# A change to a kernel

A Trainium2 kernel in raw Bass. Each change is traced through the code before it is run; then its result is given, and at the end why.

## The inputs

From the reference program:

~~~python
D_MODEL = 1024
BATCH = 1
SEQ = 512
DEPTH = 2
DEC_BATCH = 8
DEC_SEQ = 4
PAST_LEN = 512
PAGE_SIZE = 128
N_MIXERS = 2
N_ATTN_LAYERS = (DEPTH + 1) // 2
N_REC_LAYERS = DEPTH // 2
N_HEADS = 16
HEAD_DIM = D_MODEL // N_HEADS
KV_GROUPS = 2
HEADS_PER_GROUP = N_HEADS // KV_GROUPS
CMP_BLOCK = 32
CMP_STRIDE = 16
CMP_HIDDEN = 256
SEL_BLOCK = 64
SEL_TOPK = 16
WINDOW = 512
Q_BLOCK = 64
NSA_Q_COLS = N_HEADS * HEAD_DIM
NSA_KV_COLS = 6 * KV_GROUPS * HEAD_DIM
NSA_IN_COLS = NSA_Q_COLS + NSA_KV_COLS + 3 * N_HEADS
ATTN_SCALE = HEAD_DIM ** -0.5
FORCE_SCORE = 1e6
NEG_INF = -1e30
D_RNN = D_MODEL
RG_BLOCKS = 4
RG_BLOCK_DIM = D_RNN // RG_BLOCKS
RG_CONV = 4
RG_C = 8.0
D_FF = 3 * D_MODEL
FFN_CONV = 3
D_PLE = 256
ALPHA = (2 * DEPTH) ** 0.25
BETA = (8 * DEPTH) ** -0.25
LN_EPS = 1e-5
kernel_name = 'nsa_rglru_convffn_hybrid_step'
~~~

The reference program's inputs, by name, type and shape:

~~~text
x_prompt: float32 [1, 512, 1024]
x_sample: float32 [8, 4, 1024]
cache_nsa_kv: float32 [1, 40, 128, 4, 2, 64]
cache_nsa_win: float32 [1, 8, 512, 2, 2, 64]
state_rglru_h: float32 [1, 8, 1024]
state_rglru_conv: float32 [1, 8, 3, 1024]
state_ffn_conv: float32 [2, 8, 2, 6144]
page_table: int32 [8, 4]
p_prompt: float32 [2, 1, 512, 256]
p_sample: float32 [2, 8, 4, 256]
nsa_w_in: float32 [1, 1024, 1840]
nsa_w_out: float32 [1, 1024, 1024]
nsa_cmp_pe: float32 [1, 2, 32, 64]
nsa_cmp_w1: float32 [1, 2, 32, 64, 256]
nsa_cmp_b1: float32 [1, 2, 256]
nsa_cmp_w2: float32 [1, 2, 256, 64]
rg_w_in: float32 [1, 1024, 2048]
rg_conv_w: float32 [1, 4, 1024]
rg_conv_b: float32 [1, 1024]
rg_gate_a_w: float32 [1, 4, 256, 256]
rg_gate_a_b: float32 [1, 1024]
rg_gate_x_w: float32 [1, 4, 256, 256]
rg_gate_x_b: float32 [1, 1024]
rg_lambda: float32 [1, 1024]
rg_w_out: float32 [1, 1024, 1024]
ffn_w_up: float32 [2, 1024, 6144]
ffn_conv_w: float32 [2, 3, 6144]
ffn_conv_b: float32 [2, 6144]
ffn_w_down: float32 [2, 3072, 1024]
ln_mix_g: float32 [2, 1024]
ln_mix_b: float32 [2, 1024]
ln_ffn_g: float32 [2, 1024]
ln_ffn_b: float32 [2, 1024]
ple_w_proj: float32 [2, 256, 1024]
ple_w_gate: float32 [2, 1024, 1024]
~~~

## The kernel

This version passes the check below. Parts that the changes do not touch are left out, as marked.

~~~python
from contextlib import ExitStack
import numpy as np
import concourse.bass as bass
from concourse import mybir
F32 = mybir.dt.float32
F32R = mybir.dt.float32r
BF16 = mybir.dt.bfloat16
I32 = mybir.dt.int32
ALU = mybir.AluOpType
ACT = mybir.ActivationFunctionType
AX_X = mybir.AxisListType.X
P = 128
D = 1024
KT = D // P
SEQ = 512
NB, NS = 8, 4
# ... lines 17 to 21 left out
HD = 64
NJ = 8
# ... lines 24 to 31 left out
CH = KT * P
# ... lines 33 to 65 left out
C0, O0, TAKER, LAST_USER, USED_UP = plan()
N_CHUNKS = len(LAST_USER)
RAWS, SLOTS, AHEAD = 2, 4, 3
# ... lines 69 to 83 left out
def build(nc, a, outs):
    ctx = ExitStack()
    with ctx:
        def sb(name, cols, dt=F32, parts=P):
            return ctx.enter_context(nc.sbuf_tensor(name, [parts, cols], dt))
        def sem(name):
            return ctx.enter_context(nc.semaphore(name))
# ... lines 91 to 95 left out
        GH, GL = sb("GH", OPW, F32R), sb("GL", OPW, F32R)
# ... lines 97 to 99 left out
        X = sb("X", KT * TOK)
        PAR = sb("PAR", NPAR)
        IDENT, ONES = sb("IDENT", P), sb("ONES", P)
        DIAG, DMASK = sb("DIAG", P, F32R), sb("DMASK", P, F32R)
        CMASK = sb("CMASK", 4 * 32)
        SMASK = sb("SMASK", 8)
        SMALL = sb("SMALL", 512)
# ... lines 107 to 109 left out
        ARENA_AT = nc.sbuf_base
# ... lines 111 to 113 left out
        PS = ctx.enter_context(nc.psum_tensor("PS", [P, 8, 512], F32))
# ... lines 115 to 122 left out
        (CACHE, VM, KS, QS, KC, GT, GS, _, KT4, KR, XPR, VH_), at = carve(0, sizes)
        (W2, AT, HS, HPR, GTC), _ = carve(at, [256, 578, 1024, 128, TOK])
# ... lines 125 to 128 left out
        SC, ZERO = KT4[:, 0:512], SMALL[:, 499:500]
        VCZ = over("VCZ", ARENA_AT, at_kt4 + 512, 512)
        KCD = over("KCD", ARENA_AT, at_kcz, 128).rearrange("p (x g c) -> p x g c", x=2, g=2)
        (PB,), _ = carve(at, [2048])
        QF = X[:, 0:NJ * SEQ].rearrange("p (j t) -> p j t", j=NJ)
        QS2 = [t[:, 0:NJ * SEQ].rearrange("p (j t) -> p j t", j=NJ) for t in (GH, GL)]
# ... lines 135 to 171 left out
        def cached(op, b, gg):
            at = op[:, :].rearrange("p (m c) -> p m c", m=8)[:, :, gg * 256 + 32 * b:gg * 256 + 32 * b + 32]
            return at.rearrange("p m (n c) -> p n m c", n=PAGES)
# ... lines 175 to 182 left out
        phase_end = sem("phase_end")
# ... lines 184 to 187 left out
        w2_landed, st_landed, p_landed = sem("w2_landed"), sem("st_landed"), sem("p_landed")
        consts_ready = sem("consts_ready")
        in_hi, in_lo = sem("in_hi"), sem("in_lo")
# ... lines 191 to 196 stand in the diff
        win_landed = sem("win_landed")
        hid_sum, hid_ready, w2_done, w2_took = sem("hid_sum"), sem("hid_ready"), sem("w2_done"), sem("w2_took")
        tr_done, tr_took = sem("tr_done"), sem("tr_took")
        out_dma, gate_dma = sem("out_dma"), sem("gate_dma")
        sc_done, sc_masked, pc_ready = sem("sc_done"), sem("sc_masked"), sem("pc_ready")
        s_done, negmax_ready, p_ready = sem("s_done"), sem("negmax_ready"), sem("p_ready")
        c_ready = sem("c_ready")
        pt_done, pt_act, pt_dve, pv_done = sem("pt_done"), sem("pt_act"), sem("pt_dve"), sem("pv_done")
# ... lines 205 to 233 left out
        CMP_BLOCKS = (0, 3, 1, 2)
# ... lines 235 to 238 left out
        FIRST_BLOCK, CMP_BLOCK_AT = [], {}
# ... lines 240 to 263 left out
        def side_by_side(dst, u, r):
            at = dst[:, :, 0:unit(u)[0] + 1, (u % 4) * P:(u % 4 + 1) * P]
# ... lines 266 to 283 left out
        def maxima(v):
            at = 208 + 24 * (v % 2)
# ... lines 286 to 289 left out
            def did(self, ins):
                self.n += 1
                ins.then_inc(self.s, 1)
            def sync(self):
                self.eng.wait_ge(self.s, self.n)
        def wait_taken(eng, o, t=None):
            who, n = taken(o)
            if t is None:
                eng.wait_ge(act_took if who == "act" else dve_took, n)
            elif who == "act":
                eng.wait_ge(act_took, 16 * t + n)
            else:
                eng.wait_ge(dve_took, 8 * t + n)
# ... lines 303 to 306 left out
        def at_phase(eng, n):
            eng.wait_ge(phase_end, 3 * n)
            if n == 1:
                eng.wait_ge(tr_done, 2)
            elif n == 2:
                eng.wait_ge(ot_done, 2)
            elif n == 3:
                eng.wait_ge(tile_done, O0["rec"])
# ... lines 315 to 321 left out
        def split_lo(dve, c, t=None):
            s = c % SLOTS
            dve.wait_ge(hi_ready, dyn(c + 1, t, 24))
            nc.vector.tensor_tensor(LO[:, s * CH:(s + 1) * CH], RAW[:, (c % RAWS) * CH:(c % RAWS + 1) * CH],
                                    HI[:, s * CH:(s + 1) * CH].bitcast(F32), ALU.subtract).then_inc(lo_ready, 1)
# ... lines 327 to 367 left out
        def _(pool):
# ... lines 369 to 402 left out
            pool.dma_start(W2, a["cmp_w2"]).then_inc(w2_landed, 16)
            g.memset(SMALL[:, 1:2], EPS).then_inc(consts_ready, 1)
# ... lines 405 to 414 left out
            pool.dma_start(outs["ks"], KS).then_inc(out_dma, 16)
            pool.wait_ge(act_took, 7)
            gsc = a["gate_scratch"]
            with nc.allow_non_contiguous_dma(reason="48 gates per sampled token, 4 bytes each"):
                for h in range(2):
                    for bs in range(4 * NS):
                        rows = gsc[h].rearrange("(b j s) r -> b s j r", b=4, j=NJ)[bs // NS, bs % NS]
                        pool.dma_start(rows, GTC[0:48, h * HALF + HP + bs:h * HALF + HP + bs + 1]).then_inc(gate_dma, 16)
# ... lines 423 to 439 left out
            g.memset(SMALL[:, 501:502], 0.0).then_inc(phase_end, 1)
            pool.dma_start(outs["win_old"], a["win_copy"]).then_inc(out_dma, 16)
            P4 = PB.rearrange("p (u r k) -> p u r k", u=2, r=2)
            for u in range(64):
# ... lines 444 to 446 left out
                for r in range(2):
                    pr = P4[:, u % 2, r, 0:w]
                    c = 160 + 2 * (u % 2) + r
                    g0 = 48 * i + 3 * (2 * j + gg) + 1 + r
                    g.tensor_scalar(pr, pr, SMALL[:, c:c + 1], GT[:, g0:g0 + 1], ALU.mult, ALU.mult).then_inc(ps_ready, 1)
# ... lines 452 to 455 left out
            g.memset(SMALL[:, 502:503], 0.0).then_inc(phase_end, 1)
            def tail(layer, ph):
# ... lines 458 to 463 left out
                for t in range(3):
                    for n in range(16):
# ... lines 466 to 472 left out
                        g.tensor_copy(es[:, :, 0:2], ST[:, 128 * t + 16 * f:128 * t + 16 * f + 16]
                                      .rearrange("p (b c) -> p b c", b=NB)).then_inc(old_in, 1)
# ... lines 475 to 489 left out
            g.memset(SMALL[:, 503:504], 0.0).then_inc(phase_end, 1)
# ... lines 491 to 494 left out
            g.memset(SMALL[:, 504:505], 0.0).then_inc(phase_end, 1)
# ... lines 496 to 500 left out
        def _(act):
# ... lines 502 to 529 left out
            for n in range(15):
# ... lines 531 to 537 left out
                elif n < 6:
                    at = {2: 0, 3: 2, 4: 1, 5: 3}[n] * SEQ
# ... lines 540 to 543 left out
                else:
# ... lines 545 to 547 left out
                    chain.did(s.activation(QF[:, j, :].rearrange("p (h t) -> p h t", h=2), o[:, :, 0:HP], ACT.Copy,
                                           scale=SCALE))
                    qs = QS.rearrange("p (h b j s) -> p h b j s", h=2, b=4, j=NJ)
                    s.activation(qs[:, :, :, j, :], o[:, :, HP:HALF].rearrange("p h (b s) -> p h b s", b=4),
                                 ACT.Copy, scale=SCALE).then_inc(act_took, 1)
                if n < 6:
                    s.activation(KS[:, n * 32:(n + 1) * 32].rearrange("p (h t) -> p h t", h=2), o[:, :, HP:HALF],
                                 ACT.Copy).then_inc(act_took, 1)
                splits.after(n)
                if n == 6:
                    act.wait_ge(cmp_landed, 16 * NB * PAGES)
                    cmp_hi(0, GH)
                if n == 9:
                    act.wait_ge(shift_landed, 128)
                    act.wait_ge(par_landed, 32)
# ... lines 563 to 568 stand in the diff
                b = 2 * (o % 2)
                if n % 2 == 0:
                    act.wait_ge(tile_done, o + 1)
                    if n:
# ... lines 573 to 575 left out
                else:
                    act.wait_ge(hid_sum, n // 2 + 1)
                    bt = SMALL[:, 8 + n // 2:9 + n // 2]
                    hs = HS[:, hh * 512:(hh + 1) * 512].rearrange("p (r c) -> p r c", c=32)[:, :, 0:NC]
                    hp = HPR[:, hh * 64:(hh + 1) * 64].rearrange("p (r c) -> p r c", c=32)[:, :, 0:NC]
                    chain.did(s.activation(hs, hs, ACT.Gelu_apprx_tanh, bias=bt))
# ... lines 582 to 587 stand in the diff
                        for x in range(2):
                            chain.did(s.activation(KCD[64 * x:64 * x + 64, 0, gg, :], PS[64 * gg:64 * gg + 64, 5, 0:32],
                                                   ACT.Copy))
# ... lines 591 to 596 stand in the diff
                    for gg in range(2):
# ... lines 598 to 633 stand in the diff
                                       bias=SMALL[:, 16 + c:17 + c], accum_out=SMALL[:, 64 + c:65 + c])
                    if r == 0:
                        chain.did(ins)
                ins.then_inc(p_ready, 1)
            def cmp_exp(c):
                act.wait_ge(sc_masked, c + 1)
                s.activation(SC, SC, ACT.Exp).then_inc(pc_ready, 1)
            def cmp_hi_part(c):
                m = CMP_BLOCK_AT[c]
                act.wait_ge(pt_done, m + 1)
                s.activation(PCH[c % 2], PS[:, 4 + m % 2, :], ACT.Copy).then_inc(pt_act, 1)
            def out_hi(n):
# ... lines 646 to 653 stand in the diff
                    out_hi(n - 2)
                for m, r in blocks_of(u):
                    act.wait_ge(pt_done, m + 1)
# ... lines 657 to 665 left out
            def sample_exps(v):
# ... lines 667 to 669 left out
                act.wait_ge(pt_done, blocks_done(62 + v) if v < 2 else transposed(u - 1))
# ... lines 671 to 677 left out
            def sample_copy(v):
                act.wait_ge(pt_done, transposed(65 + v))
# ... lines 680 to 682 left out
            def sample_out_hi(hb):
                act.wait_ge(ot_done, hb + 1)
                xo = XH3[:, :, hb * HALF + HP:(hb + 1) * HALF].rearrange("p j (b s) -> p b j s", b=4)
                s.activation(xo, sample_out(hb).rearrange("p (b j s) -> p b j s", b=4, j=NJ), ACT.Copy).then_inc(ot_hi, 1)
# ... lines 687 to 702 left out
            s.activation(SMALL[:, 509:510], SMALL[:, 1:2], ACT.Copy).then_inc(phase_end, 1)
# ... lines 704 to 831 left out
            s.activation(SMALL[:, 509:510], SMALL[:, 1:2], ACT.Copy).then_inc(phase_end, 1)
# ... lines 833 to 880 left out
            s.activation(SMALL[:, 509:510], SMALL[:, 1:2], ACT.Copy).then_inc(phase_end, 1)
# ... lines 882 to 884 left out
        def _(dve):
# ... lines 886 to 888 left out
            def sub_lo(dst, full, hi, s):
                return v.tensor_tensor(dst, full, hi.bitcast(F32), ALU.subtract).then_inc(s, 1)
# ... lines 891 to 909 left out
            def cmp_lo_prompt(kv, hi, dst, piece):
                dve.wait_ge(cs_hi, piece + 1)
                view = lambda t: t[:, :].rearrange("p (m c) -> p m c", m=8)[:, :, 512:OPR]
                for gg in range(2):
                    cols = slice(gg * 32, gg * 32 + 32)
                    chain.did(v.tensor_tensor(view(dst)[:, :, cols],
                                              XPR[:, kv * 512 + gg * 256:kv * 512 + gg * 256 + 256]
                                              .rearrange("p (m c) -> p m c", m=8),
                                              view(hi)[:, :, cols].bitcast(F32), ALU.subtract))
                v.tensor_tensor(view(dst)[:, :, 64:66], par("pe", kv * 16, 16).rearrange("p (m c) -> p m c", m=8),
                                view(hi)[:, :, 64:66].bitcast(F32), ALU.subtract).then_inc(cs_lo, 1)
# ... lines 921 to 930 left out
            dve.wait_ge(consts_ready, 1)
            chain.did(v.memset(HS[:, :], 0.0))
            chain.did(v.memset(HPR[:, :], 0.0))
            chain.sync()
# ... lines 935 to 943 stand in the diff
                b = 2 * (o % 2)
                if n % 2:
                    dve.wait_ge(tile_done, o + 1)
# ... lines 947 to 953 stand in the diff
                                              rows(PS[:, b, 0:CUT])[:, :, 1:32], ALU.add))
                    chain.did(v.tensor_tensor(rows(HS[:, hh * 512 + CUT:(hh + 1) * 512])[:, :, 0:NC],
                                              rows(AT[:, CUT:512])[:, :, 0:NC],
                                              rows(PS[:, b + 1, 0:512 - CUT])[:, :, 1:32], ALU.add))
                    chain.did(v.tensor_tensor(rows(HPR[:, hh * 64:(hh + 1) * 64])[:, :, 0:NC],
                                              rows(AT[:, 512:576])[:, :, 0:NC],
                                              rows(PS[:, b + 1, 512 - CUT:576 - CUT])[:, :, 1:32], ALU.add))
                    bt = SMALL[:, 8 + n // 2:9 + n // 2]
                    chain.did(v.tensor_tensor(bt, AT[:, 576:577], PS[:, b + 1, 577 - CUT:578 - CUT], ALU.add))
                    chain.sync()
                    v.tensor_tensor(bt, bt, par("cmp_b1", n // 2), ALU.add).then_inc(hid_sum, 1)
                    dve.wait_ge(hid_sum, n // 2 + 1)
# ... lines 966 to 971 stand in the diff
                        for x in range(2):
                            v.tensor_tensor(KCD[64 * x:64 * x + 64, 1, gg, :], PS[rows, 5, 0:32],
                                            KCD[rows, 0, gg, :].bitcast(F32), ALU.subtract).then_inc(qk_lo, 1)
                    dve.wait_ge(tr_took, 1)
# ... lines 976 to 1003 stand in the diff
                v.tensor_reduce(nm, scores_of(u), AX_X, ALU.max, negate=True)\
                    .then_inc(negmax_ready, 1)
            def one_over_sum(u):
# ... lines 1007 to 1025 stand in the diff
                sm = SMALL[:, 192:208]
                chain.did(v.tensor_reduce(sm, sc3, AX_X, ALU.add))
                chain.sync()
                chain.did(v.reciprocal(sm, sm))
# ... lines 1030 to 1033 left out
                v.tensor_tensor(sc3, sc3, sm.unsqueeze(2).to_broadcast([P, 16, 32]), ALU.mult).then_inc(pc_scaled, 1)
            def cmp_lo_part(c):
                m = CMP_BLOCK_AT[c]
                dve.wait_ge(pt_act, m + 1)
                for jq in range(2):
                    cols = slice(256 * jq, 256 * jq + 256)
                    ins = v.tensor_tensor(PCL[c % 2][jq], PS[:, 4 + m % 2, cols], PCH[c % 2][:, cols].bitcast(F32),
                                          ALU.subtract)
                    if jq == 0:
                        chain.did(ins)
                ins.then_inc(pt_dve, 1)
# ... lines 1045 to 1055 stand in the diff
                if u % 4 == 0 and n >= 2:
                    out_lo(n - 2)
                if u < 62:
                    neg_max(u + 2)
# ... lines 1060 to 1066 left out
                if u in CMP_MASK_AT:
                    cmp_mask(CMP_MASK_AT[u])
# ... lines 1069 to 1075 left out
            def sample_max(x):
# ... lines 1077 to 1080 left out
                if x >= 2:
                    dve.wait_ge(pt_done, transposed(u - 1))
# ... lines 1083 to 1095 left out
            def sample_copy(x):
                dve.wait_ge(pt_done, transposed(65 + x))
# ... lines 1098 to 1111 left out
            def sample_sum(x):
# ... lines 1113 to 1122 left out
                v.tensor_tensor(os, os, o3[:, 2, :], ALU.add).then_inc(o_ready, 1)
# ... lines 1124 to 1150 left out
            v.memset(SMALL[:, 6:7], 0.0).then_inc(phase_end, 1)
            at_phase(dve, 2)
            dve.wait_ge(x_back, 16)
            def residual(o, k, scale):
                dve.wait_ge(tile_done, o + 1)
                dve.wait_ge(dve_took, taken(o)[1] - 1)
                v.scalar_tensor_tensor(out=halves(X3[:, k, :]), in0=halves(X3[:, k, :]), scalar=scale,
                                       in1=banks(o), op0=ALU.mult, op1=ALU.add).then_inc(dve_took, 1)
            def param_columns(layer):
                bh, bl = OPERANDS[1 - layer][0:2]
                for i, name in enumerate(("ln_mg", "ln_mb")):
# ... lines 1162 to 1165 left out
                    v.tensor_tensor(col(bl), src, col(bh).bitcast(F32), ALU.subtract).then_inc(gb_ready, 1)
            def centred(idx, o0, scale, layer=None):
                def residual_sum(_):
                    v.tensor_tensor(XS2, X3[:, 0, :], X3[:, 1, :], ALU.add).then_inc(xs_ready, 1)
                def centre(k):
# ... lines 1171 to 1173 left out
                    v.tensor_tensor(X3[:, k, :], X3[:, k, :], MP, ALU.subtract).then_inc(d_ready, 1)
# ... lines 1175 to 1178 left out
                def total(k):
# ... lines 1180 to 1185 left out
                    v.tensor_tensor(XSUM_, X3[:, 0, :] if k == 1 else XSUM_, X3[:, k, :], ALU.add).then_inc(xs_ready, 1)
                def lo(k):
                    if layer is not None:
                        hi, lo = (with_params(t)[:, k, :, 0:HALF] for t in OPERANDS[1 - layer][0:2])
                        dve.wait_ge(dg_hi, KT * layer + k + 1)
                        v.scalar_tensor_tensor(out=lo, in0=halves(X3[:, k, :]), scalar=par(f"ln_mg{layer}", k),
                                               in1=hi.bitcast(F32), op0=ALU.mult, op1=ALU.subtract).then_inc(dg_lo, 1)
                def pair(p):
                    dve.wait_ge(sq_ready, 8 * idx + 2 * p + 2)
                    v.tensor_tensor(SQ8[2 * p], SQ8[2 * p], SQ8[2 * p + 1], ALU.add).then_inc(pair_ready, 1)
# ... lines 1196 to 1201 left out
                for k in range(KT):
                    if k < FUSED:
                        residual(o0 + k, k, scale)
                    else:
                        dve.wait_ge(tile_done, o0 + k + 1)
                        chain.sync()
                        v.tensor_tensor(halves(X3[:, k, :]), halves(X3[:, k, :]), banks(o0 + k), ALU.add).then_inc(dve_took, 1)
# ... lines 1209 to 1223 left out
            def variance(idx):
                dve.wait_ge(delta_ready, 2 * idx + 2)
                dve.wait_ge(var_done, 4 * idx + 4)
                v.scalar_tensor_tensor(out=halves(LT[:, 0:TOK]), in0=PS[:, 6:8, 0:HALF], scalar=EPS, in1=halves(XSUM_),
                                       op0=ALU.add, op1=ALU.subtract).then_inc(v_ready, 1)
# ... lines 1229 to 1242 left out
            def lo_part(k, outh, outl, sem_h, h0, sem_l, idx, bias):
                dve.wait_ge(sem_h, h0 + k + 1)
                dve.wait_ge(n_ready, 8 * idx + k + 1)
                v.scalar_tensor_tensor(out=outl[:, k, :], in0=X3[:, k, :], scalar=bias, in1=outh[:, k, :].bitcast(F32),
                                       op0=ALU.add, op1=ALU.subtract).then_inc(sem_l, 1)
            def seqs(ap):
                return ap[:, SEQ + 2:U].rearrange("p (h b c) -> p h b c", h=2, b=4)[:, :, :, 0:4]
            def tail(layer):
# ... lines 1251 to 1301 left out
                def taps(m):
# ... lines 1303 to 1309 left out
                    v.scalar_tensor_tensor(out=cv, in0=e[:, 2:2 + UO], scalar=CWS[:, 4 * (n % 4) + 2:4 * (n % 4) + 3],
                                           in1=cv, op0=ALU.mult, op1=ALU.add).then_inc(ext_free, 1)
# ... lines 1312 to 1372 left out
                for k in range(KT):
# ... lines 1374 to 1378 left out
                    v.scalar_tensor_tensor(out=X3[:, k, :], in0=X3[:, k, :], scalar=par(f"ln_fb{layer}", k), in1=PP3[:, k, :],
                                           op0=ALU.add, op1=ALU.add).then_inc(y_ready, 1)
# ... lines 1381 to 1387 left out
            v.memset(SMALL[:, 6:7], 0.0).then_inc(phase_end, 1)
# ... lines 1389 to 1427 left out
            for n in range(8):
# ... lines 1429 to 1446 left out
                for h in range(2):
                    rows = RCV[:, SEQ + 3 + 28 * h:SEQ + 31 + 28 * h].rearrange("p (b c) -> p b c", b=4)[:, :, 0:4]
# ... lines 1449 to 1472 left out
            for n in range(8):
# ... lines 1474 to 1479 left out
                v.tensor_tensor_scan(REC3[:, n, HALF:HALF + HP], RR3[:, n, HALF:HALF + HP], VV3[:, n, HALF:HALF + HP],
                                     REC3[:, n, HP - 1:HP], ALU.mult, ALU.add).then_inc(h_ready, 1)
# ... lines 1482 to 1506 left out
            v.memset(SMALL[:, 6:7], 0.0).then_inc(phase_end, 1)
            at_phase(dve, 4)
            dve.wait_ge(tile_done, O0["gbr"] + 8)
# ... lines 1510 to 1513 left out
        def _(pe):
            mm, tr = nc.tensor.matmul, nc.tensor.transpose
            def wt(ring, c, k):
                at = (c % SLOTS) * CH + k * P
                return ring[:, at:at + P]
            def chunk_ready(c, t=None):
                pe.wait_ge(lo_ready, dyn(c + 1, t, 24))
            def tile(o, c, ks, xh, xl, x0, rows=P, t=None, each=None, width=HALF):
# ... lines 1522 to 1525 left out
                for n, k in enumerate(ks):
                    if each:
                        each(n)
                    for w, parts in ((wt(HI, c, k), (xh, xl)), (wt(LO, c, k), (xh,))):
                        for x in parts:
                            for h in range(2):
                                first = n == 0 and w is not None and x is xh and parts[-1] is xl
                                last = n == len(ks) - 1 and len(parts) == 1
                                ins = mm(PS[0:rows, b + h, 0:width], w[:, 0:rows], cols(x, x0 + n, h), start=first, stop=last)
                ins.then_inc(tile_done, 1)
# ... lines 1536 to 1541 stand in the diff
                h_, l_ = ((GH, GL), (XH, XL))[kv]
                b = 2 * (o % 2)
                pe.wait_ge(cs_lo, 2 * kv + 2)
                chunk_ready(c)
                wait_taken(pe, o - 2)
                for m in range(8):
                    for w, parts in ((wt(HI, c, m), (h_, l_)), (wt(LO, c, m), (h_,))):
                        for x in parts:
                            first, last = m == 0 and x is h_ and len(parts) == 2, m == 7 and len(parts) == 1
                            mm(PS[:, b, 0:CUT], w, x[:, m * OPR:m * OPR + CUT], start=first, stop=last)
                            ins = mm(PS[:, b + 1, 0:OPR - CUT], w, x[:, m * OPR + CUT:(m + 1) * OPR],
                                     start=first, stop=last)
                ins.then_inc(tile_done, 1)
                if n == 3:
                    pe.wait_ge(hid_ready, 2)
                    pe.wait_ge(w2_landed, 16)
                    for gg in range(2):
                        for hh in range(2):
                            mm(PS[64 * gg:64 * gg + 64, 4, 0:256], W2[:, hh * 64:hh * 64 + 64],
                               HS[:, hh * 512 + gg * 256:hh * 512 + gg * 256 + 256], start=hh == 0, stop=hh == 1)
                    for gg in range(2):
                        for hh in range(2):
                            ins = mm(PS[64 * gg:64 * gg + 64, 5, 0:32], W2[:, hh * 64:hh * 64 + 64],
                                     HPR[:, hh * 64 + gg * 32:hh * 64 + gg * 32 + 32], start=hh == 0, stop=hh == 1)
                    ins.then_inc(w2_done, 1)
                    pe.wait_ge(consts_ready, 1)
                    for i in range(4):
                        c0 = (i // 2) * HALF + P * (i % 2)
                        tr(PS[:, 5, 64 + 48 * i:112 + 48 * i], GTC[0:48, c0:c0 + P], IDENT[0:48, 0:48])
                    for r in range(2):
                        for kt in range(4):
# ... lines 1573 to 1603 stand in the diff
                w = P * (i + 1)
                q = QS2[gg][:, j, i * P:(i + 1) * P]
                at = scores_of(u)
                if u >= 2:
                    pe.wait_ge(p_ready, u - 1)
                for r in (slice(0, 2),) if narrow(u) else (0, 1):
                    k4 = lambda t: t[:, gg, :].rearrange("p (r k) -> p r k", r=2)[:, r, 0:w]
                    mask = DMASK[:, :].unsqueeze(1).to_broadcast([P, 2, P]) if narrow(u) else DMASK[:, :]
                    mm(at[:, r, :], q, k4(KKH), start=True, stop=False)
                    mm(at[:, r, :], q, k4(KKL), start=False, stop=False)
                    ins = mm(at[:, r, w - P:w], DIAG[:, :], mask, start=False, stop=True)
                ins.then_inc(s_done, 1)
            def trans(u, r, m):
                for x, rr in enumerate((0, 1) if r is None else (r,)):
                    kts = unit(u)[0] + 1
                    for kt in range(kts):
# ... lines 1620 to 1633 stand in the diff
                pe.wait_ge(pt_dve, m - 1)
                for n in range(4):
                    ins = tr(PS[:, 4 + m % 2, n * P:(n + 1) * P], SC[:, n * P:(n + 1) * P], IDENT[:, :])
# ... lines 1637 to 1642 stand in the diff
                if n in (6, 7):
                    pe.wait_ge(sc_masked, n - 3)
                jq = group(n)[1] // 4
                at = PS[:, 6 + n % 2, :].rearrange("p (b e t) -> p b e t", b=2, e=2)
                hi, lo = PCH[c % 2][:, 256 * jq:256 * jq + 256], PCL[c % 2][jq]
                for e in range(2):
                    for m, (v0, pc) in enumerate(((0, hi), (256, hi), (0, lo))):
                        mm(at[:, :, e, :], VCZ[:, v0 + P * e:v0 + P * e + P],
                           pc.rearrange("p (b t) -> p b t", b=2), start=m == 0 and e == 0, stop=False)
            def values(n, quarter):
                at = PS[:, 6 + n % 2, :]
# ... lines 1654 to 1657 left out
                for x in range(lo, hi):
                    r, kt = blocks[x]
                    vs = slice(r * SEQ + kt * P, r * SEQ + kt * P + P)
                    for m, (vv, pt) in enumerate(((VH, PTSH[n % 2]), (VL, PTSH[n % 2]), (VH, PTSL[n % 2]))):
                        ins = mm(at, vv[:, vs], pt[:, r, kt, :], start=False, stop=x == len(blocks) - 1 and m == 2)
# ... lines 1663 to 1676 left out
            def other_scores(x):
                hb, gg = x // 2, x % 2
                rows = slice(64 * gg, 64 * gg + 64)
# ... lines 1680 to 1683 left out
                for r in range(2):
                    for bb in range(4):
                        at = (2 + 2 * r) * 32 + 4 * (4 * hb + bb)
# ... lines 1687 to 1689 left out
            def sample_trans(x):
# ... lines 1691 to 1694 left out
                for r in range(2):
                    for kt in range(4):
                        tr(PS[:, 4 + r, kt * P:(kt + 1) * P], P4[:, u % 2, r, kt * P:(kt + 1) * P], IDENT[:, :])
                for r in range(3):
                    ins = tr(probs_t()[:, r, :], PMS2[x % 2][:, P * r:P * r + 96], IDENT[:, :])
                ins.then_inc(pt_done, 1)
            def sample_values(x):
# ... lines 1702 to 1707 left out
                seqs = [(slice(32 * bb, 32 * bb + 32), slice((4 * hb + bb) * P + gg * HD, (4 * hb + bb) * P + gg * HD + HD))
                        for bb in range(4)]
                for r in range(3):
                    for out, cols in seqs:
                        ins = mm(cached_sums(x)[out, r, :], ptm[0:96, r, out], VM[0:96, cols], start=True, stop=r == 0)
                    if r:
                        for n in range(PAGES):
                            for bb, (out, cols) in enumerate(seqs):
                                ins = mm(cached_sums(x)[out, r, :], PT2[x % 2][:, r - 1, n * P + 32 * bb:n * P + 32 * bb + 32],
                                         kept(hb, r - 1)[:, bb, n, P + gg * HD:P + gg * HD + HD], start=False, stop=n == PAGES - 1)
                ins.then_inc(pv_done, 1)
# ... lines 1719 to 1730 stand in the diff
                    pe.wait_ge(ps_ready, 2 * u + 2 if r is None else 2 * u + r + 1)
                    if m >= 2:
                        pe.wait_ge(pt_dve, m - 1)
                    trans(u, r, m).then_inc(pt_done, 1)
# ... lines 1735 to 1738 left out
                if u in CMP_SCORES_AT:
                    pe.wait_ge(ot_lo, n - 1)
                    cmp_scores(CMP_SCORES_AT[u])
# ... lines 1742 to 1951 left out
~~~

## The check

Each version is built for the chip and then run in the instruction-level simulator with its race detector on. The run must end, and the outputs must be finite and agree with the reference within bounds. A version can fail by a data race, a semaphore race, a deadlock, NaN or inf, wrong values, a read of memory that it has not written, or a refusal by the build. The simulator fills memory that was never written with NaN and refuses most reads of bytes that still belong to an earlier tile.

## Change 1, to the kernel above

~~~diff
--- before.py
+++ after.py
@@ -191,6 +191,7 @@
         mid_hi, mid_lo = sem("mid_hi"), sem("mid_lo")
         shift_landed = sem("shift_landed")
         cs_hi, cs_lo = sem("cs_hi"), sem("cs_lo")
+        q_split = sem("q_split")
         kv_out, qk_hi, qk_lo, vcz_clear = sem("kv_out"), sem("qk_hi"), sem("qk_lo"), sem("vcz_clear")
         pc_scaled = sem("pc_scaled")
         ps_ready = sem("ps_ready")
@@ -563,6 +564,11 @@
                     cmp_hi_prompt(0, GH)
             cmp_hi(1, XH)
             cmp_hi_prompt(1, XH)
+            def q_hi(at):
+                for j in range(at, at + 4, 2):
+                    for gg in range(2):
+                        rows = slice(64 * gg, 64 * gg + 64)
+                        s.activation(QS2[gg][rows, j:j + 2, :], QF[rows, j:j + 2, :], ACT.Copy).then_inc(q_split, 1)
             for n in range(8):
                 kv, hh = n // 4, (n // 2) % 2
                 o = O0["cmp"] + n
@@ -582,6 +588,7 @@
                     s.activation(hp, hp, ACT.Gelu_apprx_tanh, bias=bt).then_inc(hid_ready, 1)
                 splits.after(o)
                 if n == 3:
+                    q_hi(0)
                     act.wait_ge(tr_done, 1)
                     chain.did(s.activation(KC, PS[:, 4, 0:256], ACT.Copy))
                     for gg in range(2):
@@ -591,6 +598,7 @@
                     s.activation(GT, PS[:, 5, 64:256], ACT.Copy).then_inc(w2_took, 1)
                     s.activation(VH.rearrange("p (h c) -> p h c", h=2), PS[:, 6:8, :], ACT.Copy).then_inc(tr_took, 1)
                 if n == 4:
+                    q_hi(4)
                     act.wait_ge(kv_out, 32)
                     act.wait_ge(cs_lo, 4)
                     act.wait_ge(lo_ready, C0["w_out"])
@@ -598,36 +606,35 @@
                         for x in range(2):
                             s.activation(KKH[64 * x:64 * x + 64, gg, :], KT4[64 * gg:64 * gg + 64, 0:1024],
                                          ACT.Copy).then_inc(qk_hi, 1)
-                if n in (4, 6):
-                    for j in range(2 * n - 8, 2 * n - 4, 2):
-                        for gg in range(2):
-                            rows = slice(64 * gg, 64 * gg + 64)
-                            s.activation(QS2[gg][rows, j:j + 2, :], QF[rows, j:j + 2, :], ACT.Copy).then_inc(qk_hi, 1)
-                if n == 7:
-                    act.wait_ge(w2_done, 2)
-                    vm = VM[0:32, :].rearrange("p (h c) -> p h c", h=2)
-                    chain.did(s.activation(vm, PS[0:32, 6:8, :], ACT.Copy))
-                    act.wait_ge(vcz_clear, 1)
-                    for r in range(4):
-                        ins = s.activation(VCZ[32 * r:32 * r + 32, 64 * r:64 * r + 64],
-                                           PS[32 * r:32 * r + 32, 5, 64 * (r % 2):64 * (r % 2) + 64], ACT.Copy)
-                        if r < 3:
+                    act.wait_ge(tr_done, 2)
+                    for r in (32, 64):
+                        ins = s.activation(VM[r:r + 4, :].rearrange("p (h c) -> p h c", h=2), PS[r:r + 4, 4:6, :], ACT.Copy)
+                        if r == 32:
                             chain.did(ins)
-                    ins.then_inc(w2_took, 1)
-            act.wait_ge(tr_done, 2)
-            for r in (32, 64):
-                ins = s.activation(VM[r:r + 4, :].rearrange("p (h c) -> p h c", h=2),
-                                   PS[r:r + 4, (4 if r == 32 else 6):(6 if r == 32 else 8), :], ACT.Copy)
-                if r == 32:
-                    chain.did(ins)
-            ins.then_inc(phase_end, 1)
-            at_phase(act, 1)
+                    ins.then_inc(tr_took, 1)
+            def compressed_values():
+                act.wait_ge(w2_done, 2)
+                act.wait_ge(vcz_clear, 1)
+                for r in range(4):
+                    ins = s.activation(VCZ[32 * r:32 * r + 32, 64 * r:64 * r + 64],
+                                       PS[32 * r:32 * r + 32, 5, 64 * (r % 2):64 * (r % 2) + 64], ACT.Copy)
+                    if r < 3:
+                        chain.did(ins)
+                ins.then_inc(w2_took, 1)
+            def compressed_sampled():
+                vm = VM[0:32, :].rearrange("p (h c) -> p h c", h=2)
+                chain.did(s.activation(vm[:, 0, :], PS[0:32, 1, :], ACT.Copy))
+                s.activation(vm[:, 1, :], PS[0:32, 3, :], ACT.Copy).then_inc(w2_took, 1)
+                act.wait_ge(w2_took, 3)
+                s.activation(SMALL[:, 509:510], SMALL[:, 1:2], ACT.Copy).then_inc(phase_end, 1)
             P4 = PB.rearrange("p (u r k) -> p u r k", u=2, r=2)
             def exps(u):
                 w = P * (unit(u)[0] + 1)
                 act.wait_ge(negmax_ready, u + 1)
                 if u >= 2:
                     act.wait_ge(pt_done, blocks_done(u - 2))
+                else:
+                    act.wait_ge(w2_done, 2)
                 for r in range(2):
                     c = 2 * (u % 2) + r
                     ins = s.activation(P4[:, u % 2, r, 0:w], scores_of(u, r), ACT.Exp,
@@ -646,8 +653,10 @@
                 act.wait_ge(pv_done, n + 1)
                 s.activation(heads_of(XH3, n), sums_of(n), ACT.Copy).then_inc(ot_hi, 1)
             cmp_exp(0)
+            compressed_values()
             exps(0)
             exps(1)
+            compressed_sampled()
             for u in range(64):
                 n = u // 4
                 if u % 4 == 0 and n >= 2:
@@ -935,9 +944,23 @@
             def q_lo(at):
                 for j in range(at, at + 4, 2):
                     for gg in range(2):
-                        dve.wait_ge(qk_hi, 4 + j + gg + 1)
+                        dve.wait_ge(q_split, j + gg + 1)
                         rows, other = slice(64 * gg, 64 * gg + 64), slice(64 - 64 * gg, 128 - 64 * gg)
                         sub_lo(QS2[gg][other, j:j + 2, :], QF[rows, j:j + 2, :], QS2[gg][rows, j:j + 2, :], qk_lo)
+            sc3 = SC.rearrange("p (h c) -> p h c", c=32)
+            def cmp_mask(c):
+                i = CMP_BLOCKS[c]
+                dve.wait_ge(sc_done, c + 1)
+                if c:
+                    dve.wait_ge(pt_done, CMP_BLOCK_AT[c - 1] + 1)
+                chain.did(v.tensor_tensor(sc3, PS[:, 6 + c % 2, :].rearrange("p (h c) -> p h c", c=32),
+                                          CMASK[:, 32 * i:32 * i + 32].unsqueeze(1).to_broadcast([P, 16, 32]), ALU.add))
+                chain.sync()
+                mx = SMALL[:, 176:192]
+                chain.did(v.tensor_reduce(mx, sc3, AX_X, ALU.max))
+                chain.sync()
+                v.tensor_tensor(sc3, sc3, mx.unsqueeze(2).to_broadcast([P, 16, 32]), ALU.subtract)\
+                    .then_inc(sc_masked, 1)
             for n in range(8):
                 kv, hh = n // 4, (n // 2) % 2
                 o = O0["cmp"] + n
@@ -947,7 +970,6 @@
                     dve.wait_ge(act_took, taken(o - 1)[1])
                     if n == 5:
                         dve.wait_ge(w2_done, 1)
-                        q_lo(0)
                     rows = lambda ap: ap.rearrange("p (r c) -> p r c", c=32)
                     chain.did(v.tensor_tensor(rows(HS[:, hh * 512:hh * 512 + CUT])[:, :, 0:NC],
                                               rows(AT[:, 0:CUT])[:, :, 0:NC],
@@ -966,6 +988,7 @@
                     v.memset(SMALL[:, 6:7], 0.0).then_inc(dve_took, 1)
                 splits.after(o)
                 if n == 3:
+                    q_lo(0)
                     dve.wait_ge(w2_took, 1)
                     for gg in range(2):
                         rows = slice(64 * gg, 64 * gg + 64)
@@ -976,28 +999,30 @@
                     dve.wait_ge(kv_out, 32)
                     hv = lambda ap: ap.rearrange("p (h c) -> p h c", h=2)
                     sub_lo(hv(VL), PS[:, 6:8, :], hv(VH), qk_lo)
+                if n == 4:
+                    q_lo(4)
+                if n == 6:
+                    cmp_mask(0)
                 if n == 5:
                     dve.wait_ge(qk_hi, 4)
                     for gg in range(2):
                         rows = slice(64 * gg, 64 * gg + 64)
                         for x in range(2):
                             sub_lo(KKL[64 * x:64 * x + 64, gg, :], KT4[rows, 0:1024], KKH[rows, gg, :], qk_lo)
-                    dve.wait_ge(qk_lo, 13)
+                    dve.wait_ge(qk_lo, 17)
                     v.tensor_copy(VCZ, ZERO.to_broadcast([P, 512])).then_inc(vcz_clear, 1)
-            q_lo(4)
-            dve.wait_ge(w2_took, 2)
-            for r in range(4):
-                v.tensor_tensor(VCZ[32 * r:32 * r + 32, 256 + 64 * r:320 + 64 * r],
-                                PS[32 * r:32 * r + 32, 5, 64 * (r % 2):64 * (r % 2) + 64],
-                                VCZ[32 * r:32 * r + 32, 64 * r:64 * r + 64].bitcast(F32), ALU.subtract).then_inc(qk_lo, 1)
-            dve.wait_ge(consts_ready, 1)
+            def compressed_values():
+                dve.wait_ge(w2_took, 2)
+                for r in range(4):
+                    v.tensor_tensor(VCZ[32 * r:32 * r + 32, 256 + 64 * r:320 + 64 * r],
+                                    PS[32 * r:32 * r + 32, 5, 64 * (r % 2):64 * (r % 2) + 64],
+                                    VCZ[32 * r:32 * r + 32, 64 * r:64 * r + 64].bitcast(F32), ALU.subtract).then_inc(qk_lo, 1)
             g0 = GT[:, 0:48].rearrange("p (h r) -> p h r", r=3)[:, :, 0:1]
             dve.wait_ge(dve_took, 4)
-            v.tensor_scalar(g0, g0, SMALL[:, 0:1], None, ALU.mult).then_inc(phase_end, 1)
-            at_phase(dve, 1)
+            chain.did(v.tensor_scalar(g0, g0, SMALL[:, 0:1], None, ALU.mult))
+            v.memset(SMALL[:, 6:7], 0.0).then_inc(phase_end, 1)
             SCL = SMALL[:, 168:174]
             P4 = PB.rearrange("p (u r k) -> p u r k", u=2, r=2)
-            sc3 = SC.rearrange("p (h c) -> p h c", c=32)
             def neg_max(u):
                 dve.wait_ge(s_done, u + 1)
                 nm = SMALL[:, 16 + 2 * (u % 2):18 + 2 * (u % 2)]
@@ -1007,19 +1032,6 @@
                 dve.wait_ge(p_ready, u + 1)
                 v.reciprocal(SMALL[:, 160 + 2 * (u % 2):162 + 2 * (u % 2)],
                              SMALL[:, 64 + 2 * (u % 2):66 + 2 * (u % 2)]).then_inc(c_ready, 1)
-            def cmp_mask(c):
-                i = CMP_BLOCKS[c]
-                dve.wait_ge(sc_done, c + 1)
-                if c:
-                    dve.wait_ge(pt_done, CMP_BLOCK_AT[c - 1] + 1)
-                chain.did(v.tensor_tensor(sc3, PS[:, 6 + c % 2, :].rearrange("p (h c) -> p h c", c=32),
-                                          CMASK[:, 32 * i:32 * i + 32].unsqueeze(1).to_broadcast([P, 16, 32]), ALU.add))
-                chain.sync()
-                mx = SMALL[:, 176:192]
-                chain.did(v.tensor_reduce(mx, sc3, AX_X, ALU.max))
-                chain.sync()
-                v.tensor_tensor(sc3, sc3, mx.unsqueeze(2).to_broadcast([P, 16, 32]), ALU.subtract)\
-                    .then_inc(sc_masked, 1)
             def cmp_scale(c):
                 i = CMP_BLOCKS[c]
                 dve.wait_ge(pc_ready, c + 1)
@@ -1045,11 +1057,12 @@
             def out_lo(n):
                 dve.wait_ge(ot_hi, n + 1)
                 sub_lo(heads_of(XL3, n), sums_of(n), heads_of(XH3, n), ot_lo)
-            cmp_mask(0)
             neg_max(0)
             neg_max(1)
+            chain.sync()
             cmp_scale(0)
             one_over_sum(0)
+            compressed_values()
             one_over_sum(1)
             for u in range(64):
                 n = u // 4
@@ -1536,6 +1549,14 @@
             for n in range(15):
                 tile(n, C0["w_in"] + n, range(KT), XH3, XL3, 0, rows=48 if n == 6 else P,
                      each=(lambda k: pe.wait_ge(in_lo, k + 1)) if n == 0 else None)
+            def cmp_scores(c):
+                i = CMP_BLOCKS[c]
+                for j in range(NJ):
+                    for gg in range(2):
+                        for x in range(2):
+                            ins = mm(PS[:, 6 + c % 2, 64 * j + 32 * gg:64 * j + 32 * gg + 32],
+                                     QS2[gg][:, j, i * P:(i + 1) * P], KCD[:, x, gg, :], start=x == 0, stop=x == 1)
+                ins.then_inc(sc_done, 1)
             for n in range(8):
                 o, c = O0["cmp"] + n, C0["cmp"] + n
                 kv = n // 4
@@ -1573,31 +1594,36 @@
                             ins = tr(PS[:, 6 + r, kt * P:(kt + 1) * P],
                                      KT4[:, (2 + r) * SEQ + kt * P:(2 + r) * SEQ + (kt + 1) * P], IDENT[:, :])
                     ins.then_inc(tr_done, 1)
-            pe.wait_ge(hid_ready, 4)
-            pe.wait_ge(w2_took, 1)
-            pe.wait_ge(qk_lo, 5)
-            for b in range(NB):
-                for gg in range(2):
-                    for hh in range(2):
-                        mm(PS[0:32, 6 + b // 4, (b % 4) * P + gg * HD:(b % 4) * P + gg * HD + HD],
-                           HS[:, hh * 512 + gg * 256 + b * 32:hh * 512 + gg * 256 + b * 32 + 32],
-                           W2[:, 128 + hh * 64:128 + hh * 64 + 64], start=hh == 0, stop=hh == 1)
-            for r in range(4):
-                for gg in range(2):
-                    for hh in range(2):
-                        ins = mm(PS[32 * r:32 * r + 32, 5, gg * HD:gg * HD + HD],
-                                 HPR[:, hh * 64 + gg * 32:hh * 64 + gg * 32 + 32],
-                                 W2[:, 128 + hh * 64:128 + hh * 64 + 64], start=hh == 0, stop=hh == 1)
-            ins.then_inc(w2_done, 1)
-            pe.wait_ge(w2_took, 2)
-            pe.wait_ge(qk_hi, 12)
-            pe.wait_ge(qk_lo, 21)
-            for r, (row, tl) in enumerate(((32, 3), (64, 5))):
+                if n == 4:
+                    pe.wait_ge(w2_took, 1)
+                    pe.wait_ge(qk_lo, 8)
+                    for row, tl in ((32, 3), (64, 5)):
+                        for b in range(NB):
+                            ins = mm(PS[row:row + 4, 4 + b // 4, (b % 4) * P:(b % 4 + 1) * P],
+                                     KS[:, tl * 32 + 4 * b:tl * 32 + 4 * b + 4], IDENT[:, :], start=True, stop=True)
+                    ins.then_inc(tr_done, 1)
+                if n == 6:
+                    pe.wait_ge(q_split, 8)
+                    pe.wait_ge(qk_lo, 13)
+                    cmp_scores(0)
+                if n == 7:
+                    cmp_scores(1)
+            def compressed():
+                pe.wait_ge(hid_ready, 4)
+                pe.wait_ge(tr_took, 2)
                 for b in range(NB):
-                    ins = mm(PS[row:row + 4, 4 + 2 * r + b // 4, (b % 4) * P:(b % 4 + 1) * P],
-                             KS[:, tl * 32 + 4 * b:tl * 32 + 4 * b + 4], IDENT[:, :], start=True, stop=True)
-            ins.then_inc(tr_done, 1)
-            at_phase(pe, 1)
+                    for gg in range(2):
+                        for hh in range(2):
+                            mm(PS[0:32, 1 + 2 * (b // 4), (b % 4) * P + gg * HD:(b % 4) * P + gg * HD + HD],
+                               HS[:, hh * 512 + gg * 256 + b * 32:hh * 512 + gg * 256 + b * 32 + 32],
+                               W2[:, 128 + hh * 64:128 + hh * 64 + 64], start=hh == 0, stop=hh == 1)
+                for r in range(4):
+                    for gg in range(2):
+                        for hh in range(2):
+                            ins = mm(PS[32 * r:32 * r + 32, 5, gg * HD:gg * HD + HD],
+                                     HPR[:, hh * 64 + gg * 32:hh * 64 + gg * 32 + 32],
+                                     W2[:, 128 + hh * 64:128 + hh * 64 + 64], start=hh == 0, stop=hh == 1)
+                ins.then_inc(w2_done, 1)
             P4 = PB.rearrange("p (u r k) -> p u r k", u=2, r=2)
             def scores(u):
                 i, j, gg = unit(u)
@@ -1620,14 +1646,6 @@
                         at = (x * kts + kt) * P
                         ins = tr(PS[:, 4 + m % 2, at:at + P], P4[:, u % 2, rr, kt * P:(kt + 1) * P], IDENT[:, :])
                 return ins
-            def cmp_scores(c):
-                i = CMP_BLOCKS[c]
-                for j in range(NJ):
-                    for gg in range(2):
-                        for x in range(2):
-                            ins = mm(PS[:, 6 + c % 2, 64 * j + 32 * gg:64 * j + 32 * gg + 32],
-                                     QS2[gg][:, j, i * P:(i + 1) * P], KCD[:, x, gg, :], start=x == 0, stop=x == 1)
-                ins.then_inc(sc_done, 1)
             def cmp_trans(c):
                 m = CMP_BLOCK_AT[c]
                 pe.wait_ge(pc_scaled, c + 1)
@@ -1637,6 +1655,8 @@
                 ins.then_inc(pt_done, 1)
             def cmp_values(n):
                 c = 2 * (n // 8) + n % 2
+                if n == 0:
+                    pe.wait_ge(qk_lo, 21)
                 pe.wait_ge(pt_dve, CMP_BLOCK_AT[c] + 1)
                 if n >= 2:
                     pe.wait_ge(ot_lo, n - 1)
@@ -1719,12 +1739,16 @@
             def sample_turn(hb):
                 pe.wait_ge(o_ready, 2 * hb + 2)
                 tr(sample_out(hb), OS2[hb], IDENT[:, :]).then_inc(ot_done, 1)
-            cmp_scores(0)
+            compressed()
+            pe.wait_ge(qk_hi, 4)
+            pe.wait_ge(qk_lo, 17)
+            wait_taken(pe, O0["cmp"] + 7)
             scores(0)
             scores(1)
-            cmp_scores(1)
             for u in range(64):
                 n = u // 4
+                if u == 2:
+                    pe.wait_ge(w2_took, 3)
                 if u < 62:
                     scores(u + 2)
                 for m, r in blocks_of(u):
~~~

### Trace

1. Diff, in order.
- New semaphore `q_split`.
- ACT: `q_hi(0)` at n=3 and `q_hi(4)` at n=4 write QS2 (GH, GL). The old splits at n=4 and 6, counted on `qk_hi`, go.
- ACT n=4: VM rows 32 and 64 come from banks 4 and 5, with `tr_took` 2. VCZ rows move to `compressed_values`, VM[0:32] from banks 1 and 3 to `compressed_sampled`. `at_phase(act, 1)` goes, and exps(0) and exps(1) wait for `w2_done` 2.
- DVE: `q_lo(0)` at n=3, `q_lo(4)` at n=4, `cmp_mask(0)` at n=6, the `qk_lo` wait 13 becomes 17. VCZ low parts go between `one_over_sum(0)` and `one_over_sum(1)`. `at_phase` goes.
- PE: sampled transposes at n=4 (banks 4, 5), `cmp_scores(0)` at n=6 (bank 6), `cmp_scores(1)` at n=7 (bank 7). `compressed()` writes banks 1, 3, 5. New waits stand before scores(0), at u=2 and in `cmp_values(0)`. `at_phase` goes.

2. `qk_lo` recount. n=3: q_lo(0) gives 4, KCD 4 more, VL one: 4, 8, 9. n=4: 13. n=5: KKL gives 17. `compressed_values`: 21. All are DVE increments in its order. Waits: PE n=4 at 8 (KCD low done), PE n=6 at 13 (VL and both q_lo), DVE and PE at 17, `cmp_values(0)` at 21. Each number names the intended event. `qk_hi` now ends at 4, and the printed waits ask for 4. `q_split`: `j + gg + 1` gives 1,2,3,4 then 5,6,7,8, matching q_hi's order.

3. Does q_hi(0) overwrite GH while PE still reads it for n=0..3? ACT at n=3 has passed `act.wait_ge(hid_sum, n // 2 + 1)` = 2. DVE gives that only after `dve.wait_ge(tile_done, o + 1)` for n=3, which is PE's last matmul on GH and GL. q_lo(0) on DVE is behind the same tile wait. The n=4..7 tiles use XH and XL. QF was written by ACT at tiles 7 to 14, with AT copies and gelu steps between; n=3 is also beyond the hid_sum handshakes.

4. PE transposes at n=4 write banks 4 and 5 at partitions 32-35 and 64-67. Earlier readers: ACT's KC, KCD and GT, all before `w2_took` 1; DVE's KCD low reads of bank 5, done at `qk_lo` 8. Both are awaited. The cmp tiles use `b = 2 * (o % 2)`, banks 0 to 3. ACT awaits `tr_done` 2 and reads `PS[r:r + 4, 4:6, :]` for both rows, the same banks PE used. The old bank 6:8 choice for row 64 is gone on both sides.

5. Is there a cycle in the n=3..6 steps? PE n=3 waits for `hid_ready` 2, which ACT gives before q_hi(0). ACT then waits for `tr_done` 1. DVE n=3 waits for q_split 4 and w2_took 1, both from ACT n=3. PE n=4 needs DVE's 8, which DVE reaches without PE n=4. ACT n=4 issues q_hi(4) before its `lo_ready` and `tr_done` 2 waits; DVE's split of that turn precedes q_lo(4). PE n=6 needs 13 from DVE n=4; DVE n=6 needs sc_done 1 from PE n=6. No back edge shows.

6. `cmp_scores(0)` writes bank 6, last read by VH (ACT) and VL (DVE). VL is the ninth qk_lo and follows VH as its input, so 13 covers both. `cmp_scores(1)` in bank 7 has the same cover. `cmp_mask(0)` writes SC = KT4[:, 0:512] at n=6. Its readers KKH (qk_hi 4) and KKL (qk_lo 17) were awaited at n=5, and kv_out 32 at n=3. VCZ begins 512 columns on, so it is disjoint from SC. How CMASK is made ready is in omitted lines.

7. `compressed()` writes banks 1 and 3. With O0 of cmp at 15, n=6 used banks 2, 3 and n=7 banks 0, 1. `hid_ready` 4 follows hid_sum 4, which follows DVE's last read of n=7's banks and its use of ACT's AT copy of n=6. Bank 5 is free by `tr_took` 2. The hh pairs are adjacent matmuls, so `start` clears no half-finished sum. The Trainium skill states that a first matmul clears the whole bank in the quadrants written, bits only; finished data in other columns stays.

8. Do scores(0..3) meet banks 1 and 3? Units 0-3 have i=0, as CMP_BLOCKS (0, 3, 1, 2) alternates by group, and the narrow form writes both r in one matmul, hence within one bank. `scores_of` itself is omitted. The first wide unit is 4, issued at u=2 after `pe.wait_ge(w2_took, 3)`, which is ACT's end of reading banks 1 and 3.

9. PB overlays W2, AT, HS, HPR and the start of GTC (256+578+1024+128 = 1986 of 2048). exps(0) and exps(1) write 0:128, 512:640, 1024:1152, 1536:1664. `act.wait_ge(w2_done, 2)` shows PE has finished W2, HS and HPR; AT's last read precedes hid_sum 4. GTC columns are reached only by a w=512 unit (u=5), after pt_done, which needs Pool's ps_ready and so Pool past its own first phase.

10. DVE reads bank 5 in `compressed_values`, and nothing on PE waits for 21 until `cmp_values(0)`. Can a transpose of block m=1 land in bank 5 first? Block 0 (u=0) is bank 4. Block 1, if u=1's, needs ps_ready from Pool, which needs c_ready 2 from `one_over_sum(1)`, issued behind `compressed_values` on DVE's FIFO queue. ACT's bank 5 read is before w2_took 2, which DVE awaited. If `cmp_trans(0)` were m=1, only `pc_scaled` would guard it, and that comes earlier; CMP_BLOCK_AT is omitted. Its unguarded `pe.wait_ge(pt_dve, m - 1)` beside the `if m >= 2` of the units suggests m of at least 2, and then u=1 precedes it.

11. Removed at_phase. phase_end still gets one from each of Pool, ACT and DVE. ACT's comes after exps(1) and w2_took 3; nothing before it needs Pool's unit loop. A second-phase increment needs all three to have passed the first. g0 is now on `chain.did`, and `chain.sync()` stands before `cmp_scale(0)`. PE reads DIAG and DMASK with consts_ready behind it; where they are filled is omitted, probably before the printed EPS memset.

12. DVE tail: neg_max(0) and neg_max(1) need scores only; cmp_scale(0) needs pc_ready from cmp_exp(0); one_over_sum(0) needs p_ready 1, ACT's exps(0), after ACT's compressed_values, which needs w2_done 2 and vcz_clear 1. It runs through. All operands stay legal: PSUM reads by ACT and DVE only.

13. No fault follows from printed lines. The riskiest access is the first PE write to bank 5 against DVE's VCZ subtraction, closed for unit 1 by `one_over_sum(1)` coming after `compressed_values()`. Residual risk lies in the omitted block order and constant loading. A pass is forecast.

Verdict before the run: it passes the check (chance of passing: 77 in 100).

### Result

The version passed the check. It also gave the right result on a Trainium2 chip.

## Why change 1 passed

A near version failed with a semaphore race:

~~~text
SemaphoreRace: Activation (I-2582) increments semaphore 110:phase_end from 2 to 3 and is not ordered after DVE (I-5064)'s wait for it >= 2, which can be met by Pool (I-997) (incremented it to 1) and also by this update: on hardware the wait may pass after either.
~~~

From that version to this one:

~~~diff
--- before.py
+++ after.py
@@ -624,5 +624,6 @@
             def compressed_sampled():
                 vm = VM[0:32, :].rearrange("p (h c) -> p h c", h=2)
-                s.activation(vm, PS[0:32, 1:4:2, :], ACT.Copy).then_inc(w2_took, 1)
+                chain.did(s.activation(vm[:, 0, :], PS[0:32, 1, :], ACT.Copy))
+                s.activation(vm[:, 1, :], PS[0:32, 3, :], ACT.Copy).then_inc(w2_took, 1)
                 act.wait_ge(w2_took, 3)
                 s.activation(SMALL[:, 509:510], SMALL[:, 1:2], ACT.Copy).then_inc(phase_end, 1)
@@ -1019,5 +1020,6 @@
             g0 = GT[:, 0:48].rearrange("p (h r) -> p h r", r=3)[:, :, 0:1]
             dve.wait_ge(dve_took, 4)
-            v.tensor_scalar(g0, g0, SMALL[:, 0:1], None, ALU.mult).then_inc(phase_end, 1)
+            chain.did(v.tensor_scalar(g0, g0, SMALL[:, 0:1], None, ALU.mult))
+            v.memset(SMALL[:, 6:7], 0.0).then_inc(phase_end, 1)
             SCL = SMALL[:, 168:174]
             P4 = PB.rearrange("p (u r k) -> p u r k", u=2, r=2)
@@ -1058,5 +1060,5 @@
             neg_max(0)
             neg_max(1)
-            dve.wait_ge(phase_end, 2)
+            chain.sync()
             cmp_scale(0)
             one_over_sum(0)
~~~

The easiest place to break is the gate column of `GT`. DVE scales `g0` in place, and `cmp_scale(0)` likely reads it soon after on the same engine; its body is not fully printed. The Trainium skill says the DRAIN after every DVE op does not make a same-engine read-after-write safe, so a wait or an explicit drain is needed. In the original kernel `at_phase(dve, 1)` waited for 3, the full count of one increment each from Pool, ACT and DVE, so no other subset could meet it.

The near version put the increment on the `g0` instruction and used `dve.wait_ge(phase_end, 2)`. DVE's own increment comes before the wait, and either Pool or ACT can supply the other. ACT's increment in `compressed_sampled()` is ordered neither after that wait nor after Pool's increment. The message names exactly this: ACT's step from 2 to 3 is unordered with DVE's wait for 2. Had ACT come before Pool, the wait could pass without Pool's increment.

Now `chain.did(...)` counts the `g0` write on DVE's own chain count, and `chain.sync()` before `cmp_scale(0)` waits for it. `phase_end` moves to a separate `memset`. Pool's printed scalar reads start at offset `+ 1 + r`, so they miss the column that `g0` scales. The deciding rule is that an increment which a wait does not count must be ordered after that wait or after the increments it counts; the message reports a breach of it.

The trace in hindsight. The forecast was right. Step 11 touched the deciding lines: "g0 is now on `chain.did`, and `chain.sync()` stands before `cmp_scale(0)`". It did not say why a partial count on the shared `phase_end` would race, and step 13 called bank 5 the riskiest place instead. The recounts hold: `qk_lo` 4, 8, 9, 13, 17, 21; `q_split` 1 to 8; 256+578+1024+128 = 1986. Steps 8, 10 and 11 rested partly on left-out lines: `scores_of`, the order of units, Pool's wait on `c_ready`, `CMP_BLOCK_AT`, and the filling of DIAG and DMASK. The pass settles those doubts for the simulator, and the separate correct chip run shows a right result there.

To carry over. When a full phase barrier is replaced by narrower waits, list the same-engine writes it also completed, and check, for each new wait for a partial count on a semaphore that several engines raise, that every increment it does not count is ordered after the wait or after the increments it counts. A count owned by the producing engine avoids that ambiguity.
